# A change to a kernel

A Trainium2 kernel in raw Bass. Each change is traced through the code before it is run; then its result is given, and at the end why.

## The inputs

From the reference program:

~~~python
D_MODEL = 1024
BATCH = 1
SEQ = 256
DEPTH = 1
CHUNK = 64
PLE_DIM = 256
BRANCH_WIDTH = D_MODEL // 2
N_BRANCH = 4
SG_BLOCK = 128
SG_GROUPS = 4
SG_WIDTH = BRANCH_WIDTH
GLA_HEADS = 4
GLA_DK = 64
GLA_DV = BRANCH_WIDTH // GLA_HEADS
GLA_RANK = 16
GLA_TAU = 16.0
ATT_HEADS = 8
ATT_HD = BRANCH_WIDTH // ATT_HEADS
ATT_BAND = 9
MAX_REL = 256
REL_TABLE = CHUNK + MAX_REL
CONV_WIDTH = BRANCH_WIDTH
CONV_K = 31
D_FF = 4 * D_MODEL
EPS = 1e-6
NEG_INF = -1e30
IN_SPLITS = (SG_WIDTH, SG_WIDTH,
             GLA_HEADS * GLA_DK, GLA_HEADS * GLA_DK, GLA_HEADS * GLA_DV, GLA_HEADS * GLA_DV, GLA_RANK,
             ATT_HEADS * ATT_HD, ATT_HEADS * ATT_HD, ATT_HEADS * ATT_HD,
             CONV_WIDTH, CONV_WIDTH)
IN_COLS = 2 * SG_WIDTH + 2 * GLA_HEADS * GLA_DK + 2 * GLA_HEADS * GLA_DV + GLA_RANK + 3 * ATT_HEADS * ATT_HD + 2 * CONV_WIDTH
M_HEADS = 4
M_HEAD_DIM = 128
M_WIDTH = M_HEADS * M_HEAD_DIM
M_CONV = 4
M_CHUNK = 64
A_HEADS = 8
A_HEAD_DIM = 64
N_MOD = 6
def setup_inputs(seed=0):
    out = dict(first_inputs(seed))
    for name, value in second_inputs(seed + 1).items():
        if name != "x":
            out[name + "_2"] = value
    return out
def setup_inputs(seed=0):
    import zlib
    import numpy as np
    out = dict(_drawn_inputs(seed))
    spreads = {}
    factors = {'sg_ln_g': 4.262,
     'sg_ln_b': 8.0,
     'gla_b_a': 4.42,
     'gla_norm_g': 3.788,
     'conv_dw_b': 4.11,
     'conv_ln_g': 3.356,
     'conv_ln_b': 8.0,
     'b_gate': 8.0,
     'norm3_g': 8.0,
     'b_ple_gate': 8.0,
     'ada_b_2': 2.75,
     'norm1_g_2': 8.0,
     'norm2_g_2': 8.0,
     'normf_g_2': 26.611,
     'conv_b_2': 175.21,
     'm_norm_g_2': 31.552}
    for name, (base, spread) in spreads.items():
        noise = np.random.default_rng([zlib.crc32(name.encode()), seed]).standard_normal(out[name].shape)
        drawn = base * np.exp(spread * noise) if base else spread * noise
        out[name] = jnp.asarray(drawn.astype(out[name].dtype))
    for name, factor in factors.items():
        out[name] = (out[name] * factor).astype(out[name].dtype)
    return out
~~~

## The kernel

This version passes the check below. Parts that the changes do not touch are left out, as marked.

~~~python
from contextlib import ExitStack
import numpy as np
import concourse.bass as bass
from concourse import mybir
F32 = mybir.dt.float32
F32R = mybir.dt.float32r
I32 = mybir.dt.int32
ALU = mybir.AluOpType
ACT = mybir.ActivationFunctionType
AXX = mybir.AxisListType.X
D = 1024
T = 256
KD = 8
SLAB = 8
NRAW = 5
NHL = 4
EPS = 1e-6
NEG = -1e30
FF2 = 2816
NF2 = FF2 // 128
TWO_PI = 6.283185307179586
def plan():
# ... lines 23 to 38 left out
        f("w_gate", (0, n), 0, 8, 8)
        f("w_branch", (0, n), 0, 8, 4)
    f("w_out", (0,), 0, 8, 8)
    f("w_ff1", (0,), 0, 32, 8)
    f("w_ff2", (0,), 0, 8, 32)
    f("w_ple", (0,), 0, 8, 2)
    f("w_ple_gate", (0,), 0, 8, 8)
    f("w_in_2", (0,), 0, 4, 8)
    f("w_in_2", (0,), 512, 4, 8)
    f("w_in_2", (0,), 2048, 1, 8)
    t("w_in_2", (0,), 1024, 512, 8)
    f("w_in_2", (0,), 2056, 8, 8)
    t("w_in_2", (0,), 3080, 512, 8)
    f("w_in_2", (0,), 1536, 4, 8)
    f("w_in_2", (0,), 3592, 16, 8)
    f("p_mlstm_2", (0,), 0, 8, 4)
    f("p_moba_2", (0,), 0, 8, 4)
    f("w_out_2", (0,), 0, 8, 8)
    for j in range(0, NF2, 2):
        f("w_gate_2", (0,), 128 * j, 2, 8)
        f("w_up_2", (0,), 128 * j, 2, 8)
    f("w_down_2", (0,), 0, 8, NF2)
    return p
NAMES = (["v", "gv", "gk", "cg", "ca", "ga", "u", "gq", "gr", "aq", "ak", "av",
          "gt0", "br0", "gt1", "br1", "gt2", "br2", "gt3", "br3", "wo", "ff1", "ff2", "ple", "pg",
          "mq0", "mq1", "mif", "mv", "aqk", "av2", "mo", "gab", "pm", "pa", "wo2"]
         + [f"{a}{j}" for j in range(NF2 // 2) for a in ("zg", "zu")] + ["dn"])
WIDE = ("mq0", "zg0", "zu0")
UNNORMED = ("v", "gv", "gk")
AFTER_VECTOR = ("br3", "wo", "ff2", "pa", "wo2", "dn") + tuple(f"zu{j}" for j in range(1, NF2 // 2))
ASIDE = {("gv", 1): 4}
def main_banks():
    out, n = {}, 0
    for name, (kind, w, lead, c0, m, K) in zip(NAMES, plan()):
        for p in range(2 if kind == "T" else -(-m // 2)):
            if (name, p) in ASIDE:
                out[name, p] = ASIDE[name, p]
            else:
                out[name, p] = n % 3
                n += 1
    return out
LIMIT = {("w_in", 2560): 2576, ("w_in_2", 2048): 2056}
def n_units():
    n = 0
    for kind, w, lead, c0, m, k in plan():
        n += m * k if kind == "F" else (m // 128) * k
    return n
def n_slabs():
    return -(-n_units() // SLAB)
def columns():
    off, at = {}, 0
    for name, n in (("n1g", 8), ("n2g", 8), ("n3g", 8), ("fg", 8), ("m1g", 8), ("m2g", 8), ("mfg", 8),
                    ("bgate", 32), ("bple", 8), ("clg", 4), ("clb", 4), ("cb", 4), ("cw", 124), ("glag", 4),
                    ("bmi", 1), ("bmqk", 8), ("baqk", 8), ("bav", 4), ("bmo", 4), ("bgab", 16),
                    ("c2w", 32), ("c2b", 8), ("mng", 4), ("adab", 48), ("c", 8), ("eps", 1), ("eps2", 1), ("freq", 1)):
        off[name] = at
        at += n
    return off, at
MATS = {"U": 0, "I": 128, "TRI": 256, "RT": 384, "IND": 512, "CM": 514}
NMAT = 514 + 384
def events():
    out, u = {}, 0
    for name, (kind, w, lead, c0, m, K) in zip(NAMES, plan()):
        ev = []
        if kind == "F":
            for p in range(-(-m // 2)):
                n = min(2, m - 2 * p)
                for i in range(n * K):
                    u += 1
                    if u % SLAB == 0 and i < n * K - 1:
                        ev.append(("slab", u / SLAB - 1))
                ev += [("pair", p), ("slab", u / SLAB - 1)]
        else:
            for k in range(K):
                u += m // 128
                if k == K - 1:
                    ev += [("pair", 0), ("pair", 1)]
                if u % SLAB == 0:
                    ev.append(("slab", u / SLAB - 1))
        out[name] = ev
    return out
def slab_ends():
    out, u = {}, 0
    for name, (kind, w, lead, c0, m, K) in zip(NAMES, plan()):
        if kind == "F":
            for p in range(-(-m // 2)):
                u += min(2, m - 2 * p) * K
                if u % SLAB == 0:
                    out[name, p] = u // SLAB - 1
        else:
            u += m // 128 * K
            if u % SLAB == 0:
                out[name, 0] = out[name, 1] = u // SLAB - 1
    return out
ADA = [66, 68, 70, 72, 74, 77, 79, 81] + [97 + i * 13 // 10 for i in range(40)]
SUMS = [ADA[8 * b + 7] + 2 for b in range(6)]
STEPS = {
    "r1": ([3], [4], [3, 5]),
    "xa": ([], [5, 6, 7, 8, 9], [5, 6, 7, 8]),
    "sg": ([14, 14], [8, 11, 12, 15, 16, 22, 24, 25, 26], [9, 23, 24]),
    "gla": ([19, 25, 28, 30, 32, 32, 34, 39], [20, 22, 24, 27, 29, 31, 36, 38, 41, 43],
            [20, 21, 22, 25, 33, 34, 37, 39, 42]),
    "att": ([n for h in range(4) for n in (44 + 6 * h, 48 + 6 * h, 50 + 6 * h)],
            [n for h in range(4) for n in (45 + 6 * h, 47 + 6 * h, 51 + 6 * h)],
            [n for h in range(4) for n in (45 + 6 * h, 48 + 6 * h, 50 + 6 * h)]),
    "conv": ([73, 77], [*(n for n in range(18, 72) if n not in (36, 41, 63, 64)), 75, 79, 80, 81, 82, 83],
             [73, 75, 77, 79, 80, 81, 82]),
    "trig": ([], [98, 100, 102, 104, 106, 108], [104, 110]),
    "ada": ([], ADA, [58]),
    "sums": (SUMS, [n + 1 for n in SUMS] + [SUMS[5] + 3], []),
    "r2": ([98], [96, 100, 101], [98]),
    "xb": ([], [173, 173, 174, 174, 174], [173, 173, 174, 174]),
    "emb": ([], [165, 167, 169], [165, 167, 169]),
    "A": ([183], [177, 178, 181, 186], [175, 178, 180, 184]),
    "final": ([], [202, 206, 210, 214], []),
    "ifg": ([180, 186], [181, 185, 187], [182, 183]),
    "rope": ([186, 188, 190, 192], [187, 189, 191, 193], []),
    "mlstm": ([n + i for n in (190, 202) for i in (1, 3, 5, 7, 9)],
              [190, 192, 194, 198, 201, 202, 204, 204, 206, 210, 213, 213, 214],
              [192, 195, 197, 199, 202, 204, 207, 209, 211, 213]),
    "att2": ([n for h in range(4) for n in (194 + 6 * h, 198 + 6 * h, 200 + 6 * h)],
             [n for h in range(4) for n in (195 + 6 * h, 197 + 6 * h, 201 + 6 * h)],
             [n for h in range(4) for n in (195 + 6 * h, 198 + 6 * h, 200 + 6 * h)]),
    "mfin": ([], [175], [175]),
    "mconv": ([], [*range(177, 189)], [180, 183, 186, 189]),
    "r4": ([232.5], [], []),
    "x4": ([], [234, 235, 235, 235, 235], [234, 235, 235, 235]),
    "zfin": ([], [236, 237, 238], [236, 237]),
}
TAPS = [3] * 24 + [2] * 26
class Signal:
    def __init__(self, h):
        self.h, self.n, self.value, self.fixed = h, 0, {}, False
    def up(self, *name, by=1):
        self.n += by
        for each in (name if isinstance(name[0], tuple) else (name,)):
            self.value[each] = self.n
        return self.h, by
    def at(self, *name):
        return self.h, self.value[name] if self.fixed else 0
    def has(self, *name):
        return name in self.value
class Waiting:
    def __init__(self, engine):
        self.engine, self.seen = engine, {}
    def wait_ge(self, h, value):
        if self.seen.get(h.name, 0) < value:
            self.seen[h.name] = value
            self.engine.wait_ge(h, value)
class Silent:
    def __getattr__(self, name):
        return self
    def __call__(self, *args, **kw):
        return self
def build(nc, A, out):
    ctx = ExitStack()
    COFF, NCOL = columns()
    PLAN = dict(zip(NAMES, plan()))
    NS = n_slabs()
    EVENTS, ENDS = events(), slab_ends()
    steps = [{}, {}, {}]
    for name, after in STEPS.items():
        for of, each in zip(steps, after if isinstance(after, tuple) else (after,) * 3):
            for n in each:
                of.setdefault(n, []).append(name)
    pe_steps, v_steps, s_steps = steps
    sp_steps = {}
    for n in ADA:
        sp_steps.setdefault(n, []).append("ada")
    with ctx:
        def sb(name, shape, dt=F32, c=ctx):
            return c.enter_context(nc.sbuf_tensor(name, shape, dt))
        every = []
        def signals(names):
            of = [Signal(ctx.enter_context(nc.semaphore(name))) for name in names.split()]
            every.extend(of)
            return of
        raw = sb("raw", [128, NRAW, SLAB * 128])
        whi = sb("whi", [128, NHL, SLAB * 128], F32R)
        wlo = sb("wlo", [128, NHL, SLAB * 128], F32R)
        cols = sb("cols", [128, NCOL])
        mats = sb("mats", [128, NMAT])
        ones = sb("ones", [128, 128])
        cosT = sb("cosT", [128, T])
        sinT = sb("sinT", [128, T])
        H = sb("H", [128, KD, T])
        Ahi = sb("Ahi", [128, KD, T], F32R)
        Alo = sb("Alo", [128, KD, T], F32R)
        mod = sb("mod", [128, 48])
        modg = sb("modg", [128, 24])
        shb = sb("shb", [128, 8])
        spare = sb("spare", [128, 1])[:, :]
        t512 = [sb(f"t512_{i}", [128, 512]) for i in range(2)]
        nrm = sb("nrm", [128, 5 * T])
        acc, aw, std = nrm[:, 0:T], nrm[:, T:2 * T], nrm[:, 2 * T:3 * T]
        rbc, rbc2 = nrm[:, 3 * T:4 * T], nrm[:, 4 * T:5 * T]
        hv = [t512[i][:, j * T:(j + 1) * T] for i in range(2) for j in range(2)]
        banks = [ctx.enter_context(nc.psum_tensor(f"bank{i}", [128, 512], F32)) for i in range(8)]
        p1 = ExitStack()
        s1 = lambda name, shape, dt=F32: sb(name, shape, dt, p1)
        TB = s1("TB", [128, 8, 384])
        bc1 = s1("bc1", [128, 1792])
        sgw = s1("sgw", [128, 4, 128])
        wa2 = s1("wa2", [16, 256])
        gates = s1("gates", [128, 8, T])
        merged = s1("merged", [128, 8, T])
        u_t = merged[:, 0:4, :]
        vt = merged[:, 4:8, :].rearrange("p (a b) t -> p a (b t)", a=2)
        Yhi = [s1(f"Yhi{i}", [128, 4, T], F32R) for i in range(3)]
        Ylo = [s1(f"Ylo{i}", [128, 4, T], F32R) for i in range(3)]
        St = s1("St", [128, 4, 2, 128])
        Zhi, Zlo = (Yhi[1], Yhi[2]), (Ylo[1], Ylo[2])
        gk = s1("gk", [128, 2, 256])
        gv = s1("gv", [128, 2, 512])
        gq = s1("gq", [128, 2, T])
        gr = s1("gr", [128, 4, T])
        aT = nrm[:, 0:T]
        la = s1("la", [128, 2, 256])
        lb = s1("lb", [128, 2, 256])
        aq = s1("aq", [128, 4, T])
        ak = s1("ak", [128, 4, T])
        av = s1("av", [128, 2, 512])
        ypad = s1("ypad", [128, 4, 30 + T])
        cv = s1("cv", [128, 4, T])
        cg = s1("cg", [128, 4, T])
        dec = s1("dec", [128, 2, 4])
        stat = s1("stat", [128, 16])
        scr = s1("scr", [128, 1024])
        P1 = s1("P1", [128, 2, 384])
        stat2 = s1("stat2", [128, 16])
        p1.close()
        p2 = ExitStack()
        s2 = lambda name, shape, dt=F32: sb(name, shape, dt, p2)
        Fhi = s2("Fhi", [128, 32, T], F32R)
        Flo = s2("Flo", [128, 32, T], F32R)
        Bhi = s2("Bhi", [128, 2, T], F32R)
        araw = s2("araw", [128, 3, 1024])
        aacc0 = s2("aacc0", [128, 1024])
        aacc1 = s2("aacc1", [128, 1024])
        Blo = s2("Blo", [128, 2, T], F32R)
        ple = s2("ple", [128, 8, T])
        ftmp = s2("ftmp", [128, 512])
        p2.close()
        posi, ki = ple[:, 0, :].bitcast(I32), ple[:, 1, :].bitcast(I32)
        ang, kf, pT = ple[:, 2, :], ple[:, 3, :], ple[:, 4:6, :]
        g2, csil = modg[:, 16:24], shb
        aacc = (aacc0, aacc1)
        aw2 = nrm[:, 0:2 * T]
        xb_ = Fhi[:, :, :].rearrange("p a t -> p (a t)")[:, 0:16 * (T + 2)].rearrange("p (h k t) -> p h k t", h=2, k=8)
        hib, lob = xb_[:, 0], xb_[:, 1]
        p3 = ExitStack()
        s3 = lambda name, shape, dt=F32: sb(name, shape, dt, p3)
        Mhi, Mlo = s3("Mhi", [128, 8, T], F32R), s3("Mlo", [128, 8, T], F32R)
        s3("gap", [128, 32])
        bc2 = s3("bc2", [128, 512])
        mpad = s3("mpad", [128, 8, 3 + T])
        mqk = s3("mqk", [128, 8, T])
        mv = s3("mv", [128, 2, 512])
        mo = s3("mo", [128, 4, T])
        ifg = s3("ifg", [128, T])
        ift = s3("ift", [128, 2, 8])
        lf = s3("lf", [128, 2, 4])
        bcum = s3("bcum", [128, 2, 4])
        rcol = s3("rcol", [128, 2, 4])
        a8 = s3("a8", [128, 8, T])
        a8r = s3("a8r", [128, 2, T])
        av2 = s3("av2", [128, 2, 512])
        diag = s3("diag", [128, 2, 2, 128])
        Wt = s3("Wt", [128, 2, 384])
        Wp = s3("Wp", [128, 2, 384])
        mst = s3("mst", [128, 2, 16])
        P3 = s3("P3", [128, 2, 2, 384])
        stat3 = s3("stat3", [128, 16])
        Yahi, Yalo = s3("Yahi", [128, 4, T], F32R), s3("Yalo", [128, 4, T], F32R)
        Ymhi, Ymlo = s3("Ymhi", [128, 4, T], F32R), s3("Ymlo", [128, 4, T], F32R)
        hsc = s3("hsc", [128, 2, 2, T])
        mg2 = a8
        p3g = ExitStack()
        gab = sb("gab", [128, 16, T], F32, p3g)
        p3g.close()
        hi0, lo0 = s3("hi0", [128, 8, T + 2], F32R), s3("lo0", [128, 8, T + 2], F32R)
        p3.close()
        p4 = ExitStack()
        Uhi = sb("Uhi", [128, NF2, T], F32R, p4)
        Ulo = sb("Ulo", [128, NF2, T], F32R, p4)
        sg_ = sb("sg_", [128, 2, 512], F32, p4)
        p4.close()
        def col(name, i=0, p=slice(0, 128)):
            return cols[p, COFF[name] + i:COFF[name] + i + 1]
        def mat(name, n=128):
            return mats[:, MATS[name]:MATS[name] + n]
        ident = mat("I")
        pairv = lambda b: b[:, :].rearrange("p (j t) -> p j t", j=2)
        flat = lambda t, p: t[:, 2 * p:2 * p + 2, :].rearrange("p a t -> p (a t)")
        half = lambda j: slice(j * T, (j + 1) * T)
        TT = ((0, 0, 128), (1, 128, 384))
        pbuf = [(P1[:, 0, :], nrm[:, T:T + 384]), (P1[:, 1, :], nrm[:, T + 384:T + 768])]
        pbuf2 = [(P3[:, 0, 0, :], P3[:, 0, 1, :]), (P3[:, 1, 0, :], P3[:, 1, 1, :])]
        raw_in = signals(" ".join(f"raw{i}" for i in range(NRAW)))
        first_in = signals("first0 first1")
        x_in = signals("x0 x1 x2 x3")
        ar_in = signals("ar0 ar1 ar2")
        g1_in, cols_in, mats_in, bc1_in, sgw_in, wa2_in, tb_in, pos_in, pT_in, bc2_in, stored = signals(
            "g1 cols_l mats_l bc1_l sgw_l wa2_l tb_l pos_l pT_l bc2_l stored")
        hi, lo_v, mm, drained_s, drained_v = signals("hi lo_v mm drained_s drained_v")
        sq, added, summed, root, rstd = signals("sq added summed root rstd")
        ones_v, pad_g, sgm_g, tbm_g, mpad_g = signals("ones_v pad_g sgm_g tbm_g mpad_g")
        xh_s, xh_v = signals("xh_s xh_v")
        xa_m, xa_s, xa_v = signals("xa_m xa_s xa_v")
        xb_m, xb_s, xb_v = signals("xb_m xb_s xb_v")
        x4_m, x4_s, x4_v = signals("x4_m x4_s x4_v")
        ga_s, ga_v = signals("gain_s gain_v")
        ah_s, ah_v = signals("ahead_s ahead_v")
        xf_s, xf_v, xu_m, xu_s, xu_v = signals("xf_s xf_v xu_m xu_s xu_v")
        emb_s, emb_v, emb_m = signals("emb_s emb_v emb_m")
        conv_v, conv_s, conv_pe = signals("conv_v conv_s conv_pe")
        sg_v, sg_s, sg_pe = signals("sg_v sg_s sg_pe")
        gla_v, gla_s, gla_pe = signals("gla_v gla_s gla_pe")
        att_v, att_s, att_pe = signals("att_v att_s att_pe")
        att2_v, att2_s, att2_pe = signals("att2_v att2_s att2_pe")
        gate_s, merge_v, merge_s = signals("gate_s merge_v merge_s")
        res_v, trig_v, trig_s = signals("res_v trig_v trig_s")
        ada_v, ada_s, ada_pe, red_v, mod_v, mod_s = signals("ada_v ada_s ada_pe red_v mod_v mod_s")
        r2_v, aw_v, aw_pe, aw_s, rb_v = signals("r2_v aw_v aw_pe aw_s rb_v")
        shift_s, shift_v, mqk_v, mqk_s = signals("shift_s shift_v mqk_v mqk_s")
        fin_v, fin_s, ifg_v, ifg_s, ifg_pe = signals("fin_v fin_s ifg_v ifg_s ifg_pe")
        ml_v, ml_s, ml_pe, rope_v, rope_pe = signals("ml_v ml_s ml_pe rope_v rope_pe")
        mo_s, gab_s, merge2_v, merge2_s = signals("mo_s gab_s merge2_v merge2_s")
        zg_v, zg_s, fg_s, out_v = signals("zg_v zg_s fg_s out_v")
        def landed(s):
            return raw_in[s % NRAW].at(s)
        def low(s):
            return lo_v.at(s)
        main = {of: banks[n] for of, n in main_banks().items()}
        def drained(name, p):
            return (drained_s if drained_s.has(name, p) else drained_v).at(name, p)
        def sync_program(sp):
            w = Waiting(sp)
            def load_slab(s):
                if s >= NRAW:
                    w.wait_ge(*hi.at(s - NRAW))
                    w.wait_ge(*low(s - NRAW))
                sp.dma_start(raw[:, s % NRAW, :], A["stream"][s]).then_inc(*raw_in[s % NRAW].up(s, by=16))
            def fetch(n):
                if n < 48:
                    if n >= 3:
                        w.wait_ge(*ada_v.at(n - 3))
                    else:
                        w.wait_ge(*gla_s.at("hi", 3))
                        w.wait_ge(*gla_v.at("lo", 3))
                        w.wait_ge(*gla_pe.at("o", 1))
                    sp.dma_start(araw[:, n % 3, :], A["ada"][n % 8, :, (n // 8) * 1024:(n // 8) * 1024 + 1024]
                                 ).then_inc(*ar_in[n % 3].up(n, by=16))
            def ada():
                fetch(0)
                fetch(1)
                for n in range(48):
                    fetch(n + 2)
                    yield
            tasks = {"ada": ada()}
            def load_x(p):
                sp.dma_start(H[:, 2 * p:2 * p + 2, :], A["xT"][:, 2 * p:2 * p + 2, :]).then_inc(*x_in[p].up("in", by=16))
            load_x(0)
            for q in range(2):
                c = slice(q * 512, q * 512 + 512)
                sp.dma_start(raw[:, 0, c], A["stream"][0][:, c]).then_inc(*first_in[q].up("in", by=16))
                if q == 0:
                    load_x(1)
            load_slab(1)
            load_x(2)
            load_x(3)
            load_slab(2)
            sp.dma_start(cols[:, 8:NCOL], A["cols"][:, 8:NCOL]).then_inc(*cols_in.up("in", by=16))
            load_slab(3)
            load_slab(4)
            sp.dma_start(mats[:, :], A["mats"]).then_inc(*mats_in.up("in", by=16))
            for s in range(5, 7):
                load_slab(s)
            for name in NAMES:
                if name == "gq":
                    sp.dma_start(TB[:, :, :], A["TB"]).then_inc(*tb_in.up("in", by=16))
                if name == "ff1":
                    w.wait_ge(*mm.at("wo", 3))
                    sp.dma_start(posi, A["pos"]).then_inc(*pos_in.up("in", by=16))
                    sp.dma_start(pT, A["pT"]).then_inc(*pT_in.up("in", by=16))
                if name == "mq0":
                    w.wait_ge(*mm.at("pg", 3))
                    w.wait_ge(*aw_v.at(3))
                    sp.dma_start(bc2[:, :], A["bc2"]).then_inc(*bc2_in.up("in", by=16))
                for what, n in EVENTS[name]:
                    if what == "pair":
                        continue
                    for s in ((7, 8) if n == 1 else (n + 7,)):
                        if n >= 1 and n == int(n) and s < NS:
                            load_slab(int(s))
                    for task in sp_steps.get(n, ()):
                        if task in tasks:
                            next(tasks[task], None)
                    if n == 7:
                        sp.dma_start(bc1[:, :], A["bc1"]).then_inc(*bc1_in.up("in", by=16))
                        sp.dma_start(sgw[:, :, :], A["sgw"]).then_inc(*sgw_in.up("in", by=16))
                        sp.dma_start(wa2[:, :], A["wa2"]).then_inc(*wa2_in.up("in", by=16))
            for p in range(4):
                w.wait_ge(*out_v.at(p))
                sp.dma_start(out[:, 2 * p:2 * p + 2, :], H[:, 2 * p:2 * p + 2, :]).then_inc(*stored.up(p, by=16))
            w.wait_ge(*stored.at(3))
        def tensor_program(pe):
            w = Waiting(pe)
            def total(tag, b):
                w.wait_ge(*ones_v.at("set"))
                w.wait_ge(*added.at(tag, 3))
                pe.matmul(banks[b][:, 0:T], ones[:, :], acc, start=True, stop=True).then_inc(*summed.up(tag))
            def r1():
                w.wait_ge(*ones_v.at("set"))
                w.wait_ge(*added.at("r1", 3))
                for tt in range(2):
                    for j in range(2):
                        i = pe.matmul(banks[5][:, tt:tt + 1], t512[0][:, j * T + tt * 128:j * T + tt * 128 + 128],
                                      ones[:, 0:1], start=j == 0, stop=j == 1)
                i.then_inc(*summed.up("r1c"))
                for j in range(2):
                    i = pe.matmul(banks[3][:, 0:T], ones[:, :], t512[0][:, half(j)], start=j == 0, stop=j == 1)
                i.then_inc(*summed.up("r1"))
                yield
            def conv():
                w.wait_ge(*att_v.at("lo", 3))
                for ct in range(4):
                    w.wait_ge(*conv_v.at("tap", 30, ct))
                    i = pe.matmul(banks[3][:, 0:T], ones[:, :], cv[:, ct, :], start=ct == 0, stop=ct == 3)
                i.then_inc(*conv_pe.up("mean"))
                yield
                w.wait_ge(*conv_s.at("sq"))
                for ct in range(4):
                    i = pe.matmul(banks[3][:, 0:T], ones[:, :], ypad[:, ct, 0:T], start=ct == 0, stop=ct == 3)
                i.then_inc(*conv_pe.up("var"))
            def sg():
                for gp in range(2):
                    b = banks[(4, 7)[gp]]
                    w.wait_ge(*sgm_g.at("set"))
                    w.wait_ge(*sg_v.at("done", 1))
                    w.wait_ge(*drained("gv", 1))
                    for j in range(2):
                        g = 2 * gp + j
                        for n in range(2):
                            i = pe.matmul(b[:, j * 256 + n * 128:j * 256 + n * 128 + 128],
                                          vt[:, n, g * 128:(g + 1) * 128], sgw[:, g, :], start=True, stop=True)
                    i.then_inc(*sg_pe.up(gp))
                    yield
            def gla():
                w.wait_ge(*drained_v.at("ga", 0))
                w.wait_ge(*wa2_in.at("in"))
                for tt in range(2):
                    i = pe.matmul(banks[5][:, tt * 256:(tt + 1) * 256], aT[0:16, tt * 128:(tt + 1) * 128], wa2[:, :],
                                  start=True, stop=True)
                i.then_inc(*gla_pe.up("z"))
                yield
                w.wait_ge(*mats_in.at("in"))
                w.wait_ge(*gla_v.at("la"))
                for tt in range(2):
                    i = pe.matmul(banks[5][:, tt * 256:(tt + 1) * 256], mat("U"), la[:, tt, :], start=True, stop=True)
                i.then_inc(*gla_pe.up("U"))
                for pr in range(2):
                    for tt in range(2):
                        i = pe.matmul(banks[6][:, 4 * pr + 2 * tt:4 * pr + 2 * tt + 2],
                                      la[:, tt, pr * 128:(pr + 1) * 128], mat("IND", 2), start=True, stop=True)
                i.then_inc(*gla_pe.up("IND"))
                yield
                w.wait_ge(*drained("gv", 1))
                w.wait_ge(*gla_v.at("kd"))
                w.wait_ge(*gla_s.at("dec"))
                for c in range(4):
                    tt, ps = c // 2, slice(64 * (c % 2), 64 * (c % 2) + 64)
                    b = banks[(5, 6, 7, 5)[c]]
                    if c == 2:
                        w.wait_ge(*sg_v.at("add", 1, 1))
                    if c == 3:
                        w.wait_ge(*gla_v.at("state", 0))
                    for pr in range(2):
                        i = pe.matmul(b[:, pr * 256:(pr + 1) * 256], lb[ps, tt, pr * 128:(pr + 1) * 128],
                                      gv[ps, tt, pr * 256:(pr + 1) * 256], start=True, stop=True)
                    i.then_inc(*gla_pe.up("c", c))
                    if c % 2:
                        yield
                for hf in range(2):
# ... lines 523 to 589 left out
            def r2():
                total("r2", 3)
                yield
            def normed():
                w.wait_ge(*added.at("A", 3))
                for j in range(2):
                    i = pe.matmul(banks[7][:, 0:T], ones[:, :], t512[0][:, half(j)], start=j == 0, stop=j == 1)
                i.then_inc(*summed.up("A"))
                yield
            def ifg_task():
                w.wait_ge(*drained("mif", 0))
                for tt in range(2):
                    i = pe.transpose(banks[3][:, tt * 128:tt * 128 + 128], ifg[:, tt * 128:(tt + 1) * 128], ident)
                i.then_inc(*ifg_pe.up("t"))
                yield
                w.wait_ge(*ifg_v.at("lf"))
                b = banks[3]
                pe.matmul(b[:, 0:4], mat("TRI"), lf[:, 0, :], start=True, stop=True)
                pe.matmul(b[:, 4:8], mat("TRI"), lf[:, 1, :], start=True, stop=False)
                pe.matmul(b[:, 4:8], ones[:, :], lf[:, 0, :], start=False, stop=True).then_inc(*ifg_pe.up("b"))
# ... lines 610 to 652 left out
            def rope():
                for p in range(4):
                    b = banks[5 + p % 2]
                    w.wait_ge(*drained("aqk", p))
                    if p >= 2:
                        w.wait_ge(*rope_v.at("m", p - 2))
                    for j in range(2):
                        i = pe.matmul(b[:, j * T:(j + 1) * T], mat("RT"), a8[:, 2 * p + j, :], start=True, stop=True)
                    i.then_inc(*rope_pe.up(p))
                    yield
# ... lines 663 to 698 left out
            def r4():
                total("r4", 3)
                yield
# ... lines 702 to 780 left out
            def bank(name, p):
                if (name, p) in ASIDE:
                    return banks[ASIDE[name, p]]
                if len(held) >= 3:
                    w.wait_ge(*drained(*held[-3]))
                held.append((name, p))
                return banks[(len(held) - 1) % 3]
            def weights(n=1):
                nonlocal u
                s, o = u // SLAB, u % SLAB
                if o == 0:
                    w.wait_ge(*hi.at(s))
                    w.wait_ge(*low(s))
                u += n
                at = slice(o * 128, (o + n) * 128)
                return whi[:, s % NHL, at], wlo[:, s % NHL, at]
            def tick():
                for task in pe_steps.get(u / SLAB - 1, ()):
                    if task in tasks:
                        next(tasks[task], None)
# ... lines 801 to 882 left out
        def vector_program(v):
            w = Waiting(v)
            lows = set()
            def low_part(s):
                if s >= NS or s in lows:
                    return
                lows.add(s)
                w.wait_ge(*hi.at(s))
                if s >= NHL:
                    w.wait_ge(*mm.at("slab", s - NHL))
                v.tensor_tensor(wlo[:, s % NHL, :], raw[:, s % NRAW, :], whi[:, s % NHL, :].bitcast(F32),
                                ALU.subtract).then_inc(*lo_v.up(s))
            def add_squares(tag, p, t):
                w.wait_ge(*sq.at(tag, p))
                if p:
                    w.wait_ge(*added.at(tag, p - 1))
                    v.tensor_tensor(acc, acc, t[:, 0:T], ALU.add).then_inc(*added.up(tag, p, 0))
                    w.wait_ge(*added.at(tag, p, 0))
                    v.tensor_tensor(acc, acc, t[:, T:2 * T], ALU.add).then_inc(*added.up((tag, p)))
                else:
                    v.tensor_tensor(acc, t[:, 0:T], t[:, T:2 * T], ALU.add).then_inc(*added.up((tag, p)))
            def reciprocal(tag, dst):
                w.wait_ge(*root.at(tag))
                v.reciprocal(dst, std).then_inc(*rstd.up(tag))
# ... lines 907 to 920 left out
                def rest(k):
                    w.wait_ge(*s_.at(k))
                    v.scalar_tensor_tensor(out=Alo[:, k, :], in0=hv[k % 4], scalar=shift(k),
                                           in1=Ahi[:, k, :].bitcast(F32), op0=ALU.add, op1=ALU.subtract
                                           ).then_inc(*v_.up(k))
# ... lines 926 to 935 left out
            def r1():
                w.wait_ge(*root.at("r1c"))
                v.reciprocal(stat[:, 10:12], stat[:, 8:10]).then_inc(*rstd.up("r1c"))
                reciprocal("r1", rbc)
                yield
            def xa():
                w.wait_ge(*rstd.at("r1"))
                yield from split_x(lambda k: col("n1g", k), rbc, xa_m, xa_s, xa_v,
                                   lambda k: Ahi[:, k, :], lambda k: Alo[:, k, :])
# ... lines 945 to 1090 left out
            def weigh(hp, buf, st, v_, s_):
                for hf in range(2):
                    w.wait_ge(*s_.at("x", hp, hf))
                    v.reciprocal(st[:, 8 * hf + 6:8 * hf + 8], st[:, 8 * hf + 4:8 * hf + 6]
                                 ).then_inc(*v_.up("r", hp, hf))
                for hf in range(2):
                    w.wait_ge(*v_.at("r", hp, hf))
                    for j, x, y in TT:
                        i = v.tensor_scalar(buf[hf][0][:, x:y], buf[hf][0][:, x:y],
                                            st[:, 8 * hf + 6 + j:8 * hf + 7 + j], None, ALU.mult)
                    i.then_inc(*v_.up("w", hp, hf))
            def att():
                w.wait_ge(*tbm_g.at("set"))
                for hp in range(4):
                    scores(hp, 4, pbuf, stat2, lambda h: TB[:, h, :], att_v, att_s, att_pe)
                    yield
                    weigh(hp, pbuf, stat2, att_v, att_s)
                    yield
                    w.wait_ge(*att_s.at("hi", hp))
                    v.tensor_tensor(Ylo[1][:, hp, :], banks[3][:, 0:T], Yhi[1][:, hp, :].bitcast(F32), ALU.subtract
                                    ).then_inc(*att_v.up("lo", hp))
                    yield
            def att2():
                for hp in range(4):
                    scores(hp, 5, pbuf2, stat3, lambda h: mat("CM", 384), att2_v, att2_s, att2_pe, 0.125)
                    yield
                    weigh(hp, pbuf2, stat3, att2_v, att2_s)
                    yield
                    w.wait_ge(*att2_s.at("hi", hp))
                    v.tensor_tensor(Yalo[:, hp, :], t512[1 - hp % 2][:, 0:T], Yahi[:, hp, :].bitcast(F32),
                                    ALU.subtract).then_inc(*att2_v.up("lo", hp))
                    yield
# ... lines 1123 to 1190 left out
            def r2():
                fg = cols[:, COFF["fg"]:COFF["fg"] + 8]
                v.tensor_tensor(g2, fg, fg, ALU.mult).then_inc(*mod_v.up("fg2"))
                w.wait_ge(*mod_v.at("fg2"))
                v.tensor_scalar(g2, g2, EPS, None, ALU.add).then_inc(*mod_v.up("g2"))
                yield
                reciprocal("r2", rbc)
                yield
                w.wait_ge(*rstd.at("r2"))
                v.tensor_tensor(rbc2, rbc, rbc, ALU.mult).then_inc(*r2_v.up("sq"))
                yield
            def xb():
                w.wait_ge(*rb_v.at("rb"))
                yield from split_shifted(lambda k: modg[:, k:k + 1], lambda k: mod[:, k:k + 1], rbc2, xb_m, xb_s, xb_v)
            def x4():
                w.wait_ge(*rstd.at("r4"))
                yield from split_shifted(lambda k: modg[:, 8 + k:9 + k], lambda k: mod[:, 24 + k:25 + k], rbc,
                                         x4_m, x4_s, x4_v)
            def normed():
                w.wait_ge(*sq.at("A", 1))
                v.tensor_tensor(t512[0][:, :], t512[0][:, :], t512[1][:, :], ALU.add).then_inc(*added.up("A", 1))
                yield
                for p in (2, 3):
                    w.wait_ge(*added.at("A", p - 1))
                    w.wait_ge(*sq.at("A", p))
                    v.tensor_tensor(t512[0][:, :], t512[0][:, :], t512[1][:, :], ALU.add).then_inc(*added.up("A", p))
                    yield
                reciprocal("A", rbc)
                yield
            def final():
                w.wait_ge(*rstd.at("A"))
                for k in range(8):
                    v.scalar_tensor_tensor(out=H[:, k, :], in0=H[:, k, :], scalar=col("fg", k), in1=rbc,
                                           op0=ALU.mult, op1=ALU.mult).then_inc(*res_v.up("fin", k))
                    if k % 2:
                        yield
            def emb():
                for p in range(4):
                    ahead("pg", p, lambda k: modg[:, k:k + 1], hib, lob)
                    weighted(p)
                    yield
# ... lines 1232 to 1266 left out
            def mlstm():
                sc = float(np.float32(128 ** -0.5))
                HF = range(2)
                def diagonals(hp):
                    for i in HF:
                        h = 2 * hp + i
                        if hp:
                            w.wait_ge(*ml_pe.at("b", hp - 1, i))
                        for tt in range(2):
                            k = v.tensor_scalar(diag[:, i, tt, :], ident, rcol[:, tt, h:h + 1], None, ALU.mult)
                        k.then_inc(*ml_v.up("d", hp, i))
# ... lines 1278 to 1377 left out
            def mfin():
                fin_b(0)
                fin_b(1)
                yield
            def zfin():
                yield from fin_zu()
# ... lines 1384 to 1386 left out
            def scaled_low(k, g, hi_, lo_, tile=None):
                return v.scalar_tensor_tensor(out=lo_[:, k, 0:T], in0=H[:, k if tile is None else tile, :], scalar=g,
                                              in1=hi_[:, k, 0:T].bitcast(F32), op0=ALU.mult, op1=ALU.subtract)
            def gain(tag, p, of):
                w.wait_ge(*(drained_v if tag == "wo" else res_v).at(tag, p))
                for k in (2 * p, 2 * p + 1):
                    w.wait_ge(*ga_s.at(tag, k))
                    scaled_low(k, col(of, k), Ahi, Alo).then_inc(*ga_v.up((tag, k)))
            def ahead(tag, p, g, hi_, lo_):
                w.wait_ge(*(drained_v if tag == "wo2" else res_v).at(tag, p))
                for k in (2 * p, 2 * p + 1):
                    w.wait_ge(*ah_s.at(tag, k))
                    scaled_low(k, g(k), hi_, lo_).then_inc(*ah_v.up((tag, k)))
            def shift(tag, src, hi_, lo_):
                for c in (T, T + 1):
                    w.wait_ge(*shift_s.at(tag, c))
                    v.tensor_tensor(lo_[:, :, c], src, hi_[:, :, c].bitcast(F32), ALU.subtract
                                    ).then_inc(*shift_v.up(tag, c))
            def weighted(p):
                if p:
                    w.wait_ge(*sq.at("aw", p))
                    if p > 1:
                        w.wait_ge(*aw_v.at(p - 1))
                    else:
                        w.wait_ge(*summed.at("r3"))
                    v.tensor_tensor(aw2, araw[:, 0, 512:1024] if p == 1 else aw2, araw[:, p % 2, 512:1024], ALU.add
                                    ).then_inc(*aw_v.up(p))
# ... lines 1414 to 1430 left out
            def fin_b(p):
                w.wait_ge(*mm.at("mq0", p))
                bs = [main["mq0", p], banks[4 + p]]
                for j in range(2):
                    v.tensor_tensor(mpad[:, 2 * p + j, 3:3 + T], bs[j][:, 0:T], rbc2, ALU.mult
                                    ).then_inc(*fin_v.up("m", p, j))
                for j in range(2):
                    i = v.tensor_tensor(shb[:, 2 * p + j:2 * p + j + 1], bs[j][:, T:T + 1], col("bmqk", 2 * p + j),
                                        ALU.add)
                i.then_inc(*drained_v.up(("mq0", p)))
            def fin_zg():
                w.wait_ge(*mm.at("zg0", 0))
                bs = [main["zg0", 0], banks[4]]
                for j in range(2):
                    v.tensor_tensor(sg_[:, 0, half(j)], bs[j][:, 0:T], rbc, ALU.mult)
                for j in range(2):
                    i = v.tensor_copy(shb[:, j:j + 1], bs[j][:, T:T + 1])
                i.then_inc(*drained_v.up(("zg0", 0)))
# ... lines 1449 to 1468 left out
            def low_u(j):
                w.wait_ge(*xu_s.at(j))
                v.tensor_tensor(flat(Ulo, j), sg_[:, j % 2, :], flat(Uhi, j).bitcast(F32), ALU.subtract
                                ).then_inc(*xu_v.up(j))
# ... lines 1473 to 1587 left out
            def first_low(k):
                w.wait_ge(*x_in[k // 2].at("in"))
                w.wait_ge(*xh_s.at(k))
                scaled_low(k % 4, col("n1g", k), Yhi[1 + k // 4], Ylo[1 + k // 4], k).then_inc(*xh_v.up(k))
# ... lines 1592 to 1623 left out
            def high_part(s):
                if s >= NS or s in highs:
                    return
                highs.add(s)
                w.wait_ge(*landed(s))
                if s >= NHL:
                    w.wait_ge(*mm.at("slab", s - NHL))
                a.activation(whi[:, s % NHL, :], raw[:, s % NRAW, :], ACT.Copy).then_inc(*hi.up(s))
            def square(tag, p, t):
                a.activation(t, H[:, 2 * p:2 * p + 2, :], ACT.Square).then_inc(*sq.up((tag, p)))
            def square_root(tag, b):
                w.wait_ge(*cols_in.at("in"))
                w.wait_ge(*summed.at(tag))
                a.activation(std, banks[b][:, 0:T], ACT.Sqrt, scale=1.0 / D, bias=col("eps")).then_inc(*root.up(tag))
            def split_x(m_, s_, hi_):
                for k in range(8):
                    w.wait_ge(*m_.at(k))
                    a.activation(hi_(k), hv[k % 4], ACT.Copy).then_inc(*s_.up(k))
                    if k % 2:
                        yield
            def split_shifted(shift, m_, s_):
                for k in range(8):
                    w.wait_ge(*m_.at(k))
                    a.activation(Ahi[:, k, :], hv[k % 4], ACT.Identity, bias=shift(k)).then_inc(*s_.up(k))
                    if k % 2:
                        yield
# ... lines 1650 to 1662 left out
            def xa():
                yield from split_x(xa_m, xa_s, lambda k: Ahi[:, k, :])
# ... lines 1665 to 1726 left out
            def exps(hp, buf, st, v_, s_):
                for hf in range(2):
                    w.wait_ge(*v_.at("n", hp, hf))
                    for j, x, y in TT:
                        i = a.activation(buf[hf][0][:, x:y], buf[hf][0][:, x:y], ACT.Exp,
                                         bias=st[:, 8 * hf + 2 + j:8 * hf + 3 + j],
                                         accum_out=st[:, 8 * hf + 4 + j:8 * hf + 5 + j])
                    i.then_inc(*s_.up("x", hp, hf))
            def turned(hp, bank0, buf, s_, pe_):
                for hf in range(2):
                    w.wait_ge(*pe_.at("t", hp, hf))
                    if hp:
                        w.wait_ge(*pe_.at("o", hp - 1, hf))
                    a.activation(buf[hf][1], banks[bank0 + hf][:, 0:384], ACT.Copy).then_inc(*s_.up("p", hp, hf))
            def att():
                for hp in range(4):
                    exps(hp, pbuf, stat2, att_v, att_s)
                    yield
                    turned(hp, 6, pbuf, att_s, att_pe)
                    yield
                    w.wait_ge(*att_pe.at("o", hp, 1))
                    a.activation(Yhi[1][:, hp, :], banks[3][:, 0:T], ACT.Copy).then_inc(*att_s.up("hi", hp))
                    yield
# ... lines 1750 to 1763 left out
            def trig():
                for dst, shift, name in ((sinT, 0.0, "sin"), (cosT, float(np.float32(np.pi / 2)), "cos")):
                    w.wait_ge(*trig_v.at("angle", shift))
                    a.activation(dst[:, :], dst[:, :], ACT.Sin).then_inc(*trig_s.up(name))
                    yield
            def ada():
                a.activation(csil[:, :], cols[:, COFF["c"]:COFF["c"] + 8], ACT.Silu).then_inc(*ada_s.up("c"))
                yield
            def r2():
                square_root("r2", 3)
                w.wait_ge(*mod_v.at("g2"))
                a.activation(g2, g2, ACT.Sqrt).then_inc(*mod_s.up("g2"))
                yield
            def xb():
                yield from split_shifted(lambda k: mod[:, k:k + 1], xb_m, xb_s)
            def x4():
                yield from split_shifted(lambda k: mod[:, 24 + k:25 + k], x4_m, x4_s)
            def emb():
                for p in range(4):
                    ahead("pg", p, lambda k: modg[:, k:k + 1], hib)
                    w.wait_ge(*mod_s.at("g2"))
                    if p >= 2:
                        w.wait_ge(*aw_v.at(p - 1))
                    for j in range(2):
                        i = a.activation(araw[:, p % 2, 512 + j * T:512 + (j + 1) * T], H[:, 2 * p + j, :], ACT.Square,
                                         scale=g2[:, 2 * p + j:2 * p + j + 1])
                    i.then_inc(*sq.up("aw", p))
                    yield
            def normed():
                w.wait_ge(*xb_v.at(7))
                square("A", 0, t512[0][:, :])
                square("A", 1, t512[1][:, :])
                yield
                for p in (2, 3):
                    w.wait_ge(*added.at("A", p - 1))
                    square("A", p, t512[1][:, :])
                    yield
                w.wait_ge(*rb_v.at("rb"))
                square_root("A", 7)
                yield
            def mconv():
                for p in range(4):
                    w.wait_ge(*mqk_v.at(p, 3, 1))
                    m = mqk[:, 2 * p:2 * p + 2, :]
                    a.activation(m, m, ACT.Silu).then_inc(*mqk_s.up(p))
                    yield
            def ifg_task():
                w.wait_ge(*ifg_v.at("ift"))
                a.activation(lf[:, :, :], ift[:, :, 4:8], ACT.Abs).then_inc(*ifg_s.up("abs"))
                w.wait_ge(*ifg_s.at("abs"))
                a.activation(lf[:, :, :], lf[:, :, :], ACT.Exp, scale=-1.0).then_inc(*ifg_s.up("exp"))
                yield
                w.wait_ge(*ifg_s.at("exp"))
                a.activation(lf[:, :, :], lf[:, :, :], ACT.Ln, bias=1.0).then_inc(*ifg_s.up("ln"))
                yield
# ... lines 1819 to 1847 left out
            def mfin():
                for p in range(2):
                    w.wait_ge(*drained_v.at("mq0", p))
                    for j in range(2):
                        m = mpad[:, 2 * p + j, 3:3 + T]
                        i = a.activation(m, m, ACT.Identity, bias=shb[:, 2 * p + j:2 * p + j + 1])
                    i.then_inc(*fin_s.up(p))
                yield
            def zfin():
                w.wait_ge(*drained_v.at("zg0", 0))
                for j in range(2):
                    g = sg_[:, 0, half(j)]
                    i = a.activation(g, g, ACT.Silu, bias=shb[:, j:j + 1])
                i.then_inc(*zg_s.up("g0"))
                yield
                w.wait_ge(*zg_v.at(0))
                a.activation(flat(Uhi, 0), sg_[:, 0, :], ACT.Copy).then_inc(*xu_s.up(0))
                yield
# ... lines 1866 to 1868 left out
            def gain(tag, p, of):
                w.wait_ge(*(drained_v if tag == "wo" else res_v).at(tag, p))
                for k in (2 * p, 2 * p + 1):
                    a.activation(Ahi[:, k, :], H[:, k, :], ACT.Copy, scale=col(of, k)).then_inc(*ga_s.up((tag, k)))
            def ahead(tag, p, g, hi_):
                w.wait_ge(*(drained_v if tag == "wo2" else res_v).at(tag, p))
                w.wait_ge(*mod_v.at("gg"))
                for k in (2 * p, 2 * p + 1):
                    a.activation(hi_[:, k, 0:T], H[:, k, :], ACT.Copy, scale=g(k)).then_inc(*ah_s.up((tag, k)))
            def shift(tag, src, hi_):
                for c in (T, T + 1):
                    a.activation(hi_[:, :, c], src, ACT.Copy).then_inc(*shift_s.up(tag, c))
            def biased(name, p, b, dst, bias):
                w.wait_ge(*mm.at(name, p))
                for j in range(2):
                    i = a.activation(dst[:, 2 * p + j, :], b[:, half(j)], ACT.Identity, bias=col(bias[0], bias[1] + j))
                i.then_inc(*drained_s.up((name, p)))
            def copied(name, p, b, dst, f, **kw):
                w.wait_ge(*mm.at(name, p))
                a.activation(dst, b, f, **kw).then_inc(*drained_s.up((name, p)))
            def rows(name, p, dst, f):
                w.wait_ge(*rstd.at("r1c"))
                w.wait_ge(*mm.at(name, p))
                a.activation(dst, main[name, p][:, 0:PLAN[name][4]], f, scale=stat[:, 10 + p:11 + p]
                             ).then_inc(*drained_s.up((name, p)))
# ... lines 1894 to 2033 left out
            def first_high(k):
                w.wait_ge(*x_in[k // 2].at("in"))
                a.activation(Yhi[1 + k // 4][:, k % 4, :], H[:, k, :], ACT.Copy, scale=col("n1g", k)
                             ).then_inc(*xh_s.up(k))
# ... lines 2038 to 2086 left out
        for program, engine in programs:
            program(engine)
def _cols_of(v):
    v = np.asarray(v).reshape(-1)
    return v.reshape(-1, 128).T
def _arrays(x):
# ... lines 2093 to 2115 left out
    def put(name, v):
        c[:, off[name]:off[name] + v.shape[1]] = v
# ... lines 2118 to 2147 left out
    c[:, off["freq"]] = np.tile(inv, 4)
# ... lines 2149 to 2186 left out
def kernel(**inputs):
    import concourse.bacc as _bacc
    from concourse.bass_utils import run_bass_kernel_spmd as _run
    arrays = _arrays(inputs)
    nc = _bacc.Bacc("TRN2", target_bir_lowering=False, num_devices=1)
    A = {n: nc.dram_tensor("in_" + n, a.shape, mybir.dt.from_np(a.dtype), kind="ExternalInput").ap()
         for n, a in arrays.items()}
    o = nc.dram_tensor("out_0", (128, KD, T), F32, kind="ExternalOutput").ap()
    build(nc, A, o)
    r = _run(nc, [{"in_" + n: a for n, a in arrays.items()}], core_ids=[0])
    y = r.results[0]["out_0"]
    return np.ascontiguousarray(y.transpose(2, 1, 0).reshape(1, T, D))
~~~

## The check

Each version is built for the chip and then run in the instruction-level simulator with its race detector on. The run must end, and the outputs must be finite and agree with the reference within bounds. A version can fail by a data race, a semaphore race, a deadlock, NaN or inf, wrong values, a read of memory that it has not written, or a refusal by the build. The simulator fills memory that was never written with NaN and refuses most reads of bytes that still belong to an earlier tile.

## Change 1, to the kernel above

~~~diff
--- before.py
+++ after.py
@@ -236,6 +236,7 @@
         banks = [ctx.enter_context(nc.psum_tensor(f"bank{i}", [128, 512], F32)) for i in range(8)]
         p1 = ExitStack()
         s1 = lambda name, shape, dt=F32: sb(name, shape, dt, p1)
+        s1("gap1", [128, 32])
         TB = s1("TB", [128, 8, 384])
         bc1 = s1("bc1", [128, 1792])
         sgw = s1("sgw", [128, 4, 128])
@@ -269,6 +270,7 @@
         p1.close()
         p2 = ExitStack()
         s2 = lambda name, shape, dt=F32: sb(name, shape, dt, p2)
+        s2("gap2", [128, 24])
         Fhi = s2("Fhi", [128, 32, T], F32R)
         Flo = s2("Flo", [128, 32, T], F32R)
         Bhi = s2("Bhi", [128, 2, T], F32R)
@@ -288,6 +290,7 @@
         hib, lob = xb_[:, 0], xb_[:, 1]
         p3 = ExitStack()
         s3 = lambda name, shape, dt=F32: sb(name, shape, dt, p3)
+        s3("gap3", [128, 24])
         Mhi, Mlo = s3("Mhi", [128, 8, T], F32R), s3("Mlo", [128, 8, T], F32R)
         s3("gap", [128, 32])
         bc2 = s3("bc2", [128, 512])
@@ -319,6 +322,7 @@
         hi0, lo0 = s3("hi0", [128, 8, T + 2], F32R), s3("lo0", [128, 8, T + 2], F32R)
         p3.close()
         p4 = ExitStack()
+        sb("gap4", [128, 16], F32, p4)
         Uhi = sb("Uhi", [128, NF2, T], F32R, p4)
         Ulo = sb("Ulo", [128, NF2, T], F32R, p4)
         sg_ = sb("sg_", [128, 2, 512], F32, p4)
~~~

### Trace

1. The hunks, in order.
- p1 gains `gap1`, 32 fp32 = 128 B. Every tile from TB to stat2 moves up 128 B.
- p2 gains `gap2`, 96 B. Fhi to ftmp, and the views posi, pT, ang, kf, hib and lob, move up 96 B.
- p3 gains `gap3`, 96 B, ahead of Mhi. Everything through hi0, lo0 and gab moves up 96 B.
- p4 gains `gap4`, 64 B. Uhi, Ulo and sg_ move up 64 B.
- No semaphore, PSUM bank, shape or instruction changes. The four stacks share one base, so only the overlaps between phases move.

2. Space, in bytes per partition. The fixed part is raw 20480, whi+wlo 32768, cols 377·4=1508, mats 3592, ones 512, cosT+sinT 2048, H 8192, Ahi+Alo 16384, mod+modg+shb+spare 324, t512 4096 and nrm 5120, in all 95024. p1 is largest: TB 12288, bc1 19456, sgw 21504, wa2 22528, gates 30720, merged 38912, Y tiles 63488, St 67584, gk 69632, gv 73728, gq 75776, gr 79872, la 81920, lb 83968, aq 88064, ak 92160, av 96256, ypad 100832, cv 104928, cg 109024, dec/stat 109120, scr 113216, P1/stat2 116352 (running ends). With the gap it is 116480, total 211504. The Trainium skill gives 224 KiB less 16 KiB of descriptor scratch, about 208 KiB. About 1.2 KB remains, and rounding of cols, mats and spare to 32 B costs 80 B.

3. p2 against p1, new positions. Fhi 96–32864, Flo –65632, Bhi –67680, araw –79968, aacc0 –84064, aacc1 –88160, Blo –90208, ple –98400, ftmp –100448. p1 now has St 63616–67712, gk/gv/gq/gr 67712–80000, la/lb –84096, aq –88192, ak –92288, av –96384, ypad –100960. Formerly araw covered gk..gr exactly; now each p2 tile reaches 32 B lower relative to p1. The new pairs are araw/St tail, aacc0/gr tail, aacc1/lb tail, Blo/aq tail, and ple/av shifted by 32 B.

4. Does `fetch(0)` overwrite St while gla still reads it? The first three fetches wait on `gla_s.at("hi", 3)`, `gla_v.at("lo", 3)` and `gla_pe.at("o", 1)`. St's users are in gla, partly left out; the waits stand at the task's final hi, lo and o marks. Araw's old cover of gk, gv, gq and gr rested on those same three waits. This covers St if it is gla-only, as its name and position suggest; no printed line outside gla touches it.

5. Can aacc0 hit gr, or aacc1 hit lb, too early? The ada body is left out. Its products consume araw, whose DMA was issued after the gla waits. `fetch(n)` for n≥3 waits `ada_v.at(n - 3)`, a chain behind the same gate. lb is read by the PE at `lb[ps, tt, ...]`, before "o". gr feeds gla's output, finished before "hi", 3 and "lo", 3.

6. aacc1 against aq: it already covered all of aq and now misses aq's last 32 B. Those bytes fall under Blo, which belongs to the ple stage after wo, while attention runs at steps 44–69. Blo already lay on ak, read by the same scores.

7. Conv runs to step 83 while ada runs from 66. The ada tiles end at 88160 and ypad starts at 96384, so no ada byte reaches conv. ple's DMAs follow `w.wait_ge(*mm.at("wo", 3))`: posi 90208–91232 in ak, pT 94304–96352 in av. Both tiles were under them before.

8. Fhi and Flo against gates, merged, the Y tiles and St: they are filled from ff1 products, which follow all wo matmuls. The skill says MATMULs complete in program order, so a wait on an ff1 mark covers the earlier PE reads.

9. p3 against p2: both move 96 B. hib+lob occupy 16·258·4=16512 B, 96–16608. Mhi+Mlo+gap also occupy 16512, so bc2 starts at 16608, just past lob. The bc2 DMA, before mq0's pairs, would be in trouble if this slipped. Equal displacement preserves it.

10. p4 against p3: Uhi 64–22592, Ulo –45120, sg_ –49216. p3 has Mhi from 96 and a8/mg2 44512–52704. sg_ lies wholly inside a8, starting 608 B in instead of 640. Is mg2 still live? `fin_zg` writes sg_ after `mm.at("zg0", 0)`, later than wo2's matmuls, which need Mhi/Mlo already made from mg2. Uhi[0] starts 32 B below Mhi, where only gap bytes lie. `a.activation(flat(Uhi, 0), ...)` waits `zg_v.at(0)`, later still. hi0/lo0, from 93856, are clear of p4.

11. Operands: all gaps are multiples of 32 B, so fp32 alignment holds and partitions do not move. The gap tiles are never read, and their names differ from each other and from "gap". The `sb(..., F32, p4)` call matches its signature.

12. Weighing: the riskiest new access is the araw DMA over St's last 32 B, closed by `w.wait_ge(*gla_pe.at("o", 1))` and its two companions. Residual doubt lies in the unprinted users of St and gr, and in the 1.2 KB of space. No fault has appeared on a printed line; the forecast is that the version passes.

Verdict before the run: it passes the check (chance of passing: 88 in 100).

### Result

The version passed the check. It also gave the right result on a Trainium2 chip.

## Why change 1 passed

A near version failed with a data race:

~~~text
RaceCondition: Single-core race (core 0)
WRITE(bc2) without proper synchronization with prior op READ(Fhi) which is PE instruction #4168, but this WRITE is only synchronized with PE instructions through #4122. The current op is SDMA packets on HWDGE queue of SP (qSPDynamicHW) engines 0,1,2,3,4,5,6,7,8,9,10,11,12,13,14,15 (#239 on engine 0).
Prior Instruction I-5845 :  PE Matmult out=[dt.float32@bank4_set:[[512, 128], [1, 258]]] in=[dt.float32r@Fhi_set+3870:[[8192, 128], [1, 258]], dt.float32r@whi_set+896:[[4096, 128], [1, 128]]] start_tensor_calc=False stop_tensor_calc=False tile_size=(128, 128) tile_position=(0, 0) 
[cut]
~~~

From that version to this one:

~~~diff
--- before.py
+++ after.py
@@ -271,5 +271,5 @@
         p2 = ExitStack()
         s2 = lambda name, shape, dt=F32: sb(name, shape, dt, p2)
-        s2("gap2", [128, 32])
+        s2("gap2", [128, 24])
         Fhi = s2("Fhi", [128, 32, T], F32R)
         Flo = s2("Flo", [128, 32, T], F32R)
~~~

The tightest place is `bc2` against `lob`. `hib` and `lob` take the first 16·258·4 = 16512 B of Fhi. With `s2("gap2", [128, 24])` they span bytes 96–16608 of the shared region. `bc2` lies behind `gap3` (96 B), Mhi and Mlo (16384 B) and `gap` (128 B), so it starts at 16608 and touches without overlapping.

The rule comes from the code's sizes and the message: the `bc2` DMA waits only for `mm.at("pg", 3)` and `aw_v.at(3)`. It is issued under `if name == "mq0":`, so nothing holds it behind the matmuls of `mq0`, which read `hib` and `lob`.

In the near version `gap2` is 128 B. `lob` then ends at 16640, and its last 32 B, 8 values per partition, lie under `bc2`. The message names this pair: WRITE(bc2) against a matmul reading `Fhi_set+3870` with 258 elements. 3870 = 15·258 is `lob`'s last tile, k = 7, ending at element 4128. The write is ordered only through PE instruction #4122, while the reader is #4168. The part of Fhi that `bc2` does cover here was last read by ff2's products, before pg, so the existing wait suffices.

The trace in hindsight. The forecast was right. Step 9 decided it: it put the end of `lob` and the start of `bc2` at 16608 and saw the DMA precede `mq0`'s pairs.

Step 2 is false in "cols 377·4=1508": `columns()` sums to 380, so 1520 B, the fixed part 95036 and the total 211516. Its "costs 80 B" is false too: with 1520 B for cols the rounding adds 16, 24 and 28 B, 68 B in all. Padded to 32 B the total is 211584, leaving about 1,200 B of about 212,800.

Step 12's "the riskiest new access is the araw DMA over St's last 32 B" passes over the `bc2` boundary, where the near version failed.

Steps 4 and 5 rest on left-out parts of gla and ada, step 6 on an unprinted stage for Blo, and steps 8 and 10 on unprinted fills and reads. The pass settles the space and St doubts for this layout.

To carry over. When padding shifts memory stacks that share a base by different amounts, compute each later tile's start against the end of every earlier view still being read. Then check that the first write's wait covers those last readers, here the `bc2` DMA against the `mq0` matmuls.
